# A change to a kernel

A Trainium2 kernel in raw Bass. Each change is traced through the code before it is run; then its result is given, and at the end why.

## The inputs

From the reference program:

~~~python
D_MODEL = 1024
BATCH = 1
SEQ = 256
DEPTH = 1
D_SSM = D_MODEL // 2
SSM_GROUP = 16
N_SSM_GROUPS = D_SSM // SSM_GROUP
SSM_STATE = 64
DT_MIN = 1e-3
DT_MAX = 1e-1
N_HEADS = 8
N_KV_HEADS = 2
HEAD_DIM = 64
D_ATTN = N_HEADS * HEAD_DIM
D_KV = N_KV_HEADS * HEAD_DIM
IDX_HEADS = 16
IDX_DIM = 64
TOPK = 256
Q_BLOCK = 128
ROPE_THETA = 10000.0
N_EXPERTS = 32
TOP_K_EXPERTS = 4
D_EXPERT = D_MODEL
SWIGLU_LIMIT = 7.0
SWIGLU_ALPHA = 1.702
RMS_EPS = 1e-5
NEG = -1e30
N_BRANCHES = 2
IN_SPLITS = (D_SSM, D_ATTN, D_KV, D_KV, IDX_HEADS * IDX_DIM, IDX_DIM, IDX_HEADS, D_MODEL, D_MODEL)
D_IN = sum(IN_SPLITS)
IN_OFFSETS = tuple(sum(IN_SPLITS[:i + 1]) for i in range(len(IN_SPLITS) - 1))
kernel_name = "hybrid_s5_dsa_moe_block"
~~~

The reference program's inputs, by name, type and shape:

~~~text
x: float32 [1, 256, 1024]
norm1_g: float32 [1, 1024]
w_in: float32 [1, 1024, 4432]
b_gate: float32 [1, 2, 1024]
ssm_lam_re: float32 [1, 32, 64]
ssm_lam_im: float32 [1, 32, 64]
ssm_log_dt: float32 [1, 32]
ssm_b_re: float32 [1, 32, 64, 16]
ssm_b_im: float32 [1, 32, 64, 16]
ssm_c_re: float32 [1, 32, 16, 64]
ssm_c_im: float32 [1, 32, 16, 64]
ssm_d: float32 [1, 32, 16]
w_glu: float32 [1, 512, 512]
b_glu: float32 [1, 512]
w_proj_ssm: float32 [1, 512, 1024]
w_proj_attn: float32 [1, 512, 1024]
w_out: float32 [1, 1024, 1024]
norm2_g: float32 [1, 1024]
w_router: float32 [1, 1024, 32]
b_router: float32 [1, 32]
w_moe_in: float32 [1, 32, 1024, 2048]
b_moe_in: float32 [1, 32, 2048]
w_moe_out: float32 [1, 32, 1024, 1024]
b_moe_out: float32 [1, 32, 1024]
norm_f_g: float32 [1024]
~~~

## The kernel

This version passes the check below. Parts that the changes do not touch are left out, as marked.

~~~python
import math
from contextlib import ExitStack
import numpy as np
import concourse.bass as bass
from concourse import mybir
P = 128
T = 256
TT = T // P
D = 1024
KD = D // P
DS = 512
KS = DS // P
G, PS, H = 32, 64, 16
NCH = G * PS // P
NH, NKV, HD = 8, 2, 64
IH, ID = 16, 64
NSEL = min(256, T // 4)
NE, TOPE, F = 32, 4, 1024
KF = F // P
LIMIT, ALPHA = 7.0, 1.702
EPS = 1e-5
NEG = -1e30
GONE = -3e38
FAR = 1024.0
SLOTS = 64
PASSES = T // SLOTS
NX = 8
LEAD = 6
TWO_PI = 2.0 * math.pi
C_U, C_Q, C_K, C_V, C_QI, C_KI, C_WI, C_GS, C_GA, C_END = 0, 512, 1024, 1152, 1280, 2304, 2368, 2384, 3408, 4432
TOK = [(C_QI + 221 * n, min(221, C_GS - C_QI - 221 * n)) for n in range(5)] \
    + [(C_K, 256), (C_Q, 256), (C_Q + 256, 256)]
NTOK = C_GS - C_Q
TB_ID, TB_COS, TB_SIN, TB_SLOT, TB_EXP, TB_TRI, TB_ONE, TB_CAUSAL, TB_END = \
    [int(v) for v in np.cumsum([0, P, TT * 64, TT * 32, SLOTS, NE, P, P, TT * T])]
def constant_tables():
    t = np.zeros((P, TB_END), np.float32)
    t[:, TB_ID:TB_ID + P] = np.eye(P)
    inv = (np.float32(10000.0) ** (-np.arange(32, dtype=np.float32) / np.float32(32))).astype(np.float32)
    pos = np.arange(T, dtype=np.float32)
    ang = (pos[:, None] * inv[None, :]).astype(np.float32).astype(np.float64)
    cos, sin = np.cos(ang).astype(np.float32), np.sin(ang).astype(np.float32)
    for tt in range(TT):
        rows = slice(tt * P, tt * P + P)
        t[:, TB_COS + 64 * tt:TB_COS + 64 * tt + 64] = np.concatenate([cos[rows], cos[rows]], 1)
        t[:, TB_SIN + 32 * tt:TB_SIN + 32 * tt + 32] = sin[rows]
        t[:, TB_CAUSAL + T * tt:TB_CAUSAL + T * tt + T] = np.where(
            np.arange(T)[None, :] <= (tt * P + np.arange(P))[:, None], 0.0, NEG)
    t[:, TB_SLOT:TB_SLOT + SLOTS] = FAR + np.arange(SLOTS)
    t[:, TB_EXP:TB_EXP + NE] = np.arange(NE)
    t[:, TB_TRI:TB_TRI + P] = np.arange(P)[:, None] < np.arange(P)[None, :]
    t[:, TB_ONE:TB_ONE + P] = 1.0
    return t
JOBS = (["X0", "X1", "X2", "X3", "U0", "U1", "T0", "T1", "T2", "T3", "T4", "T5", "T6", "T7"]
# ... lines 55 to 58 left out
JOB = {name: n for n, name in enumerate(JOBS)}
CHUNKS = (["U0", "U1"] + [f"T{n}" for n in range(8)] + [f"S{n}" for n in range(4)] + ["A0", "GLU", "A1", "A2", "A3"]
          + ["PS0", "PS1", "PA0", "PA1"] + [f"W{n}" for n in range(4)])
CHUNK = {name: n for n, name in enumerate(CHUNKS)}
NSLOT = 4
SLOT = {name: n % NSLOT for n, name in enumerate(CHUNKS)}
def loads_until(name):
    return CHUNK[name] // NSLOT + 1
def before(name):
    return CHUNKS[CHUNK[name] - NSLOT]
def build(nc, io, out):
    fp32, i32, u32 = mybir.dt.float32, mybir.dt.int32, mybir.dt.uint32
    ALU, ACT, AX = mybir.AluOpType, mybir.ActivationFunctionType, mybir.AxisListType
    with ExitStack() as ctx:
        def sb(name, shape, dt=fp32):
            return ctx.enter_context(nc.sbuf_tensor(name, shape, dt))
        def sem(name):
            return ctx.enter_context(nc.semaphore(name))
        SW = 2048
        NW_IN, NW_OUT = KD, KF // 2
        NW = NW_IN + NW_OUT
        ring = sb("ring", [P, NW * SW])
        def early(at, *dims):
            n = int(np.prod(dims))
            v = ring[:, at:at + n]
            if len(dims) == 2:
                v = v.rearrange("p (a b) -> p a b", a=dims[0])
            return v
# ... lines 87 to 91 left out
        c_nat = [early(15360 + 512 * n, 4, P) for n in range(2)]
        gate_s, gate_a = early(16384, KD, T), early(18432, KD, T)
        prod_out = [early(18432 + n * 4 * T, 4, T) for n in range(4)]
        p_ssm = early(14336, KD, T)
        y_ssm, y_att = early(20480, KS, T), early(21504, KS, T)
        c_t = [early(23552 + 512 * n, 4, P) for n in range(2)]
        table = sb("table", [P, TB_END])
        x = sb("x", [P, TT, D])
        xs = sb("xs", [P, TT, D])
        x_t = sb("x_t", [P, KD, T])
        wbuf = sb("wbuf", [P, NSLOT, SW])
        mixed = sb("mixed", [P, KD, T])
        u_in = sb("u_in", [P, KS, T])
        b_in, b_out = [u_in[:, 2 * n:2 * n + 2, :].rearrange("p k t -> p (k t)") for n in range(2)]
        vec_rows = sb("vec_rows", [72, P])
        dt_rows = sb("dt_rows", [NCH, P])
        dt_pair = sb("dt_pair", [NCH, 2])
        vec = sb("vec", [P, 72])
        par = sb("par", [P, 24, NCH])
        stat = sb("stat", [P, 64])
        w_rout = sb("w_rout", [P, KD, NE])
        b_rout = sb("b_rout", [P, NE])
        late = sb("late", [P, 7840])
        flag = sb("flag", [1, 1], i32)
        ident = table[:, TB_ID:TB_ID + P]
        cos_t = table[:, TB_COS:TB_COS + TT * 64].rearrange("p (t d) -> p t d", t=TT)
        sin_t = table[:, TB_SIN:TB_SIN + TT * 32].rearrange("p (t d) -> p t d", t=TT)
        slot_no = table[:, TB_SLOT:TB_SLOT + SLOTS]
        exp_no = table[:, TB_EXP:TB_EXP + NE]
        tri = table[:, TB_TRI:TB_TRI + P]
        ones = table[:, TB_ONE:TB_ONE + P]
        causal = table[:, TB_CAUSAL:TB_CAUSAL + TT * T].rearrange("p (t s) -> p t s", t=TT)
        V_G1, V_G2, V_BG, V_BGLU, V_D, V_LR, V_LI = 0, 8, 16, 32, 36, 40, 56
        L_RE, L_IM = vec[:, V_LR:V_LR + NCH], vec[:, V_LI:V_LI + NCH]
        ptok = late[:, 0:TT * NTOK].rearrange("p (t n) -> p t n", t=TT)
        o = TT * NTOK
        b_t = [late[:, o + 2048 * n:o + 2048 * n + 2048].rearrange("p (j c) -> p j c", c=P) for n in range(2)]
        score = late[:, o:o + TT * T].rearrange("p (t s) -> p t s", t=TT)
# ... lines 130 to 138 left out
        logit = xs[:, :, :].rearrange("p t (h s) -> p (t h) s", s=T)
        prob_t = mixed[:, :, :].rearrange("p k t -> p (k t)")
        glu_g = prod[0]
        y_raw, y_gelu = prod[2], prod[3]
        def cut(at, n):
            return late[:, at:at + n]
        h_tok, gate_z, lin_z, sig, act = [cut(512 * n, 512) for n in range(5)]
        h_sel = cut(2560, 512).rearrange("p (j q s) -> p j q s", q=2, s=SLOTS)
        act_t = cut(3072, 512).rearrange("p (j q s) -> p j q s", q=2, s=SLOTS)
        y_tok = cut(3584, 512)
        gated = cut(4096, TT * 2 * SLOTS).rearrange("p (t q s) -> p t q s", t=TT, q=2)
        one_hot = cut(4352, TT * SLOTS).rearrange("p (t s) -> p t s", t=TT)
        chosen = cut(4480, 4 * SLOTS).rearrange("p (n s) -> p n s", n=4)
        def act_tile(k):
            return act_t[:, 2 * (k // 4) + k % 2, k // 2 % 2, :]
        place = cut(4736, TT * NE).rearrange("p (t e) -> p t e", t=TT)
        gates_two = cut(4800, TT * 2 * NE).rearrange("p (t q e) -> p t q e", t=TT, q=2)
        gates = gates_two[:, :, 0, :]
        gates_t = late[0:2 * NE, 4928:4928 + T]
        gated_t = cut(5184, 2 * T).rearrange("p (q t) -> p q t", q=2)
        rsum = cut(512, T)
        picked = cut(768, TT * NE).rearrange("p (t e) -> p t e", t=TT)
        rlog = cut(832, TT * NE).rearrange("p (t e) -> p t e", t=TT)
        top8 = cut(896, TT * 8).rearrange("p (t k) -> p t k", t=TT)
        top8i = late[:, 912:912 + TT * 8].bitcast(u32).rearrange("p (t k) -> p t k", t=TT)
        top8f = cut(928, TT * 8).rearrange("p (t k) -> p t k", t=TT)
        topw = cut(944, TT * 8).rearrange("p (t k) -> p t k", t=TT)
        hot4 = cut(960, TT * TOPE * NE).rearrange("p (t k e) -> p t k e", t=TT, k=TOPE)
        hot4w = cut(1216, TT * TOPE * NE).rearrange("p (t k e) -> p t k e", t=TT, k=TOPE)
        final = xs
        ps = ctx.enter_context(nc.psum_tensor("ps", [P, 8, 512], fp32))
        rot = [ps[:, 0, :], ps[:, 1, :]]
        extra = [wbuf[:, SLOT[f"W{n}"], :] for n in range(4)] \
            + [mixed[:, :, :].rearrange("p k t -> p (k t)"), cut(5792, SW),
               x_t[:, :, :].rearrange("p k t -> p (k t)"), x[:, :, :].rearrange("p t d -> p (t d)")]
        gfin = ring[:, 0:D]
        ident_in, tables_in, vec_in, misc_in, bnat_in, cnat_in = [sem(n) for n in (
            "ident_in", "tables_in", "vec_in", "misc_in", "bnat_in", "cnat_in")]
        x_in = [sem(f"x_in{t}") for t in range(TT)]
        spare_ok = sem("spare_ok")
        w_slot_in = [sem(f"w_slot_in{n}") for n in range(NSLOT)]
        zeroed = sem("zeroed")
        sum_sq, root, x_norm = sem("sum_sq"), sem("root"), sem("x_norm")
# ... lines 182 to 191 left out
        logit_done, logit_used, row_max, expd, prob_ok, att_done, att_out = [sem(n) for n in (
            "logit_done", "logit_used", "row_max", "expd", "prob_ok", "att_done", "att_out")]
        gated_a = sem("gated_a")
        proj_done, mixed_ok, wout_done, x1_ok = [sem(n) for n in ("proj_done", "mixed_ok", "wout_done", "x1_ok")]
        rlogit_sb = sem("rlogit_sb")
        rlogit, top_ok, top_exp, picked_ok, placed, route_ok, flag_ok, gates_tr, gates_t_ok = [sem(n) for n in (
            "rlogit", "top_ok", "top_exp", "picked_ok", "placed", "route_ok", "flag_ok", "gates_tr",
            "gates_t_ok")]
        moe_in = [sem(f"moe_in{n}") for n in range(NW)]
        extra_in = [sem(f"extra_in{n}") for n in range(NX)]
# ... lines 202 to 210 left out
        sum_open, squared, tile_ok, first_sum_ok, under_gains = sem("sum_open"), sem("squared"), sem("tile_ok"), sem("first_sum_ok"), sem("under_gains")
# ... lines 212 to 221 left out
        def chunk_view(name):
            slot = wbuf[:, SLOT[name], :]
            wide = slot.rearrange("p (k n) -> p k n", k=KD)
            deep = slot.rearrange("p (k n) -> p k n", k=KS)
            n = int(name[-1]) if name != "GLU" else 0
            if name == "GLU":
                return deep, w_glu
            if name[:2] == "PS":
                return deep, w_ps[:, :, 512 * n:512 * n + 512]
            if name[:2] == "PA":
                return deep, w_pa[:, :, 512 * n:512 * n + 512]
            if name[0] == "T":
                c, w = TOK[n]
                return wide[:, :, 0:w], w_in[:, :, c:c + w]
            c = {"U": C_U, "S": C_GS, "A": C_GA}.get(name[0])
            src = w_out if c is None else w_in
            return wide, src[:, :, (c or 0) + 256 * n:(c or 0) + 256 * n + 256]
        def chunk_arrived(eng, name):
            eng.wait_ge(w_slot_in[SLOT[name]], 16 * loads_until(name))
        def chunk_done(name):
            if name == "GLU":
                return rot_done, JOB["GLU1"] + 1
            if name[:2] == "PS":
                return rot_done, JOB[f"PS{2 * int(name[-1]) + 1}"] + 1
            if name[:2] == "PA":
                return proj_done, 2 * (int(name[-1]) + 1)
            if name[0] == "W":
                return wout_done, int(name[1]) + 1
            return rot_done, JOB[name] + 1
        def expert_chunk(e, c):
            if c < NW_IN:
                return io["w_moe_in"][bass.ds(e, 1), c * P:(c + 1) * P, :].rearrange("o p n -> p (o n)")
            r = (c - NW_IN) * 2 * P
            return io["w_moe_out"][bass.ds(e, 1), r:r + 2 * P, :].rearrange("o (k p) n -> p (o k) n", p=P)
        def ring_slot(c):
            v = ring[:, c * SW:(c + 1) * SW]
            return v if c < NW_IN else v.rearrange("p (k n) -> p k n", k=2)
        def passes(eng, one_pass):
            one_pass(0, 0)
            eng.wait_ge(flag_ok, 1)
            most = eng.value_load(flag[0:1, 0:1], min_val=0, max_val=T)
            with eng.Fori(1, PASSES) as c:
                with eng.If(most > c * SLOTS):
                    one_pass(c, c * NE)
                eng.end_ifs()
        def split(n):
            return NCH if n < 32 else 10
        block = ctx.enter_context(nc.Block())
        @block.sync
        def _(sp):
            sp.dma_start(x[:, 0, :], io["x"][0:P, :]).then_inc(x_in[0], 16)
            for at, src, n in vector_rows:
                sp.dma_start(vec_rows[at:at + n, :], src.rearrange("(r c) -> r c", c=P)).then_inc(vec_in, 16)
            sp.dma_start(dt_pair[:, :], io["ssm_log_dt"].rearrange("(j g) -> j g", g=2)).then_inc(vec_in, 16)
            def load(name):
                if CHUNK[name] >= NSLOT:
                    sp.wait_ge(*chunk_done(before(name)))
                dst, src = chunk_view(name)
                sp.dma_start(dst, src).then_inc(w_slot_in[SLOT[name]], 16)
            load("U0")
            load("U1")
            sp.wait_ge(zeroed, 4)
            for n, name in enumerate(("ssm_b_re", "ssm_b_im")):
                src = io[name].rearrange("(j two) p h -> two p j h", two=2)
                for q in range(2):
                    dst = b_nat[n][64 * q:64 * q + 64].rearrange("p a (b two h) -> p two (a b) h", two=2, h=H)
                    sp.dma_start(dst[:, q], src[q]).then_inc(bnat_in, 16)
            for n, name in enumerate(("ssm_c_re", "ssm_c_im")):
                src = io[name].rearrange("(a b) h p -> b h a p", b=8)
                for b in range(8):
                    q = b % 2
                    sp.dma_start(c_nat[n][16 * b:16 * b + 16, :, 64 * q:64 * q + 64], src[b]).then_inc(cnat_in, 16)
            sp.dma_start(w_rout[:, :, :], io["w_router"].rearrange("(k p) e -> p k e", p=P)).then_inc(misc_in, 16)
            sp.dma_start(b_rout[:, :], io["b_router"].unsqueeze(0).to_broadcast([P, NE])).then_inc(misc_in, 16)
            def load_first(slots):
                for n in slots:
                    sp.dma_start(ring_slot(n), expert_chunk(0, n)).then_inc(moe_in[n], 16)
            for name in CHUNKS[2:CHUNK["A3"]]:
                load(name)
            sp.wait_ge(scanned, 8)
            load_first((0, 1, 2, 3, 6))
            for name in CHUNKS[CHUNK["A3"]:CHUNK["W2"]]:
                load(name)
            sp.wait_ge(rot_free, JOB["GLU1"] + 1)
            sp.wait_ge(y_ssm_ok, 1)
            load_first((4, 5))
            load("W2")
            load("W3")
            sp.wait_ge(mixed_ok, 4)
            load_first(range(7, NW))
            for n in range(4):
                sp.dma_start(b_in[NE * n:NE * n + NE], io["b_moe_in"][:, 512 * n:512 * n + 512]).then_inc(b_in_in, 16)
            for n in range(2):
                sp.dma_start(b_out[NE * n:NE * n + NE], io["b_moe_out"][:, 512 * n:512 * n + 512]).then_inc(
                    b_out_in, 16)
            for n, done in enumerate(((wout_done, 1), (wout_done, 2), (wout_done, 3), (wout_done, 4),
                                      (wout_done, 4), (att_done, 2), (rlogit, 1), (x_norm, 2 * TT))):
                sp.wait_ge(*done)
                if n == NX - 1:
                    sp.wait_ge(sum_open, 1)
                sp.dma_start(extra[n], expert_chunk(1, n)).then_inc(extra_in[n], 16)
            def one_pass(c, first):
                def load_chunk(e, n, odd):
                    sp.wait_ge(chunk_used, (e + first - (2 if n < NX else 1)) * NW + n + 1)
                    dst, done = (extra[n], extra_in[n]) if odd and n < NX else (ring_slot(n), moe_in[n])
                    sp.dma_start(dst, expert_chunk(e, n)).then_inc(done, 16)
                if isinstance(c, int):
                    for e in range(2, LEAD + 1):
                        for n in range(NX):
                            load_chunk(e, n, e % 2)
                        for n in range(NX, NW):
                            load_chunk(e - 1, n, (e - 1) % 2)
                    for n in range(NX, NW):
                        load_chunk(LEAD, n, 0)
                    for n in range(NW):
                        load_chunk(LEAD + 1, n, 1)
                with sp.Fori(LEAD // 2 + 1 if isinstance(c, int) else 0, NE // 2) as m:
                    for odd in range(2):
                        for n in range(NW):
                            load_chunk(2 * m + odd, n, odd)
            passes(sp, one_pass)
            sp.dma_start(gfin, io["norm_f_g"].unsqueeze(0).to_broadcast([P, D])).then_inc(gfin_in, 16)
            for t in range(TT):
                sp.wait_ge(out_ready[t], 1)
                sp.dma_start(out[t * P:(t + 1) * P, :], final[:, t, :]).then_inc(stored, 16)
            sp.wait_ge(stored, 16 * TT)
        @block.gpsimd
        def _(gp):
            chain = [0]
            def link(ins):
                chain[0] += 1
                ins.then_inc(g_chain, 1)
                gp.wait_ge(g_chain, chain[0])
# ... lines 355 to 373 left out
            def rope(c, heads, job, parts=None):
                src = ptok[:, :, c - C_Q:c - C_Q + 64 * heads].rearrange("p t (h d) -> p t h d", d=64)
                a = mixed[:, :, :].rearrange("p k t -> p (k t)")[:, 0:TT * heads * 64].rearrange(
                    "p (t h d) -> p t h d", t=TT, d=64)
                b = xs[:, :, :].rearrange("p k t -> p (k t)")[:, 0:TT * heads * 64].rearrange(
                    "p (t h d) -> p t h d", t=TT, d=64)
                cb = cos_t.unsqueeze(2).to_broadcast([P, TT, heads, 64])
                sn = sin_t.unsqueeze(2).to_broadcast([P, TT, heads, 32])
                gp.wait_ge(rot_free, JOB[job] + 1)
                gp.tensor_tensor(a, src, cb, ALU.mult)
                gp.tensor_tensor(b[:, :, :, 0:32], src[:, :, :, 32:64], sn, ALU.mult)
                link(gp.tensor_tensor(b[:, :, :, 32:64], src[:, :, :, 0:32], sn, ALU.mult))
                for hs, dst in parts or [(slice(0, heads), src)]:
                    gp.tensor_tensor(dst[:, :, :, 0:32], a[:, :, hs, 0:32], b[:, :, hs, 0:32], ALU.subtract)
                    ins = gp.tensor_tensor(dst[:, :, :, 32:64], a[:, :, hs, 32:64], b[:, :, hs, 32:64], ALU.add)
                ins.then_inc(roped, 1)
                ropes[0] += 1
                gp.wait_ge(roped, ropes[0])
            ropes = [0]
            def rotated(i):
                gp.wait_ge(scanned, 2 * i + 2)
                if i:
                    gp.wait_ge(y_done, i)
                gp.tensor_tensor(xs_re, prod_out[0], prod_out[1], ALU.subtract)
                gp.tensor_tensor(xs_im, prod_out[2], prod_out[3], ALU.add).then_inc(x_state, 1)
            gp.wait_ge(c_ready, 1)
            gp.wait_ge(tables_in, 16)
            rope(C_QI, IH, "T4")
            rotated(0)
            rope(C_K, NKV, "T5")
            rotated(1)
            gp.wait_ge(bu_done, 4)
            rope(C_KI, 1, "T4", [(slice(0, 1), ki_two[:, :, n:n + 1, :]) for n in range(2)])
            rotated(2)
            qv = ptok[:, :, 0:NH * HD].rearrange("p t (h g d) -> p g t h d", g=2, d=HD)
            rope(C_Q, NH, "T7", [(slice(4 * g, 4 * g + 4), qv[:, g]) for g in range(2)])
            rotated(3)
            gp.memset(ki_t, 0.0).then_inc(zeroed, 1)
            gp.wait_ge(att_done, 2)
            gp.memset(gated_t, 0.0).then_inc(zeroed, 1)
        @block.scalar
        def _(ac):
            ac.dma_start(ident, io["tables"][:, TB_ID:TB_ID + P]).then_inc(ident_in, 16)
            ac.dma_start(x[:, 1, :], io["x"][P:2 * P, :]).then_inc(x_in[1], 16)
            ac.dma_start(table[:, TB_ID + P:], io["tables"][:, TB_ID + P:]).then_inc(tables_in, 16)
            chain = [0]
            def link(ins):
                chain[0] += 1
                ins.then_inc(a_chain, 1)
                ac.wait_ge(a_chain, chain[0])
            def squares(t):
                return ac.activation(mixed[:, 4 * t:4 * t + 4, :], x[:, t, :].rearrange("p (k s) -> p k s", k=4),
                                     ACT.Square, accum_out=stat[:, t:t + 1])
            def ready(function):
                link(ac.activation(stat[:, 61:62], stat[:, 60:61], function))
            ac.wait_ge(spare_ok, 1)
# ... lines 430 to 434 left out
            ac.wait_ge(sum_sq, 2)
            ac.activation(stat[:, 4:6], stat[:, 2:4], ACT.Sqrt).then_inc(root, 1)
            def job(name):
                ac.wait_ge(rot_done, JOB[name] + 1)
                return rot[JOB[name] % 2]
            def norm_t(name, n, gain):
                b = job(name)
                for k in (2 * n, 2 * n + 1):
                    i = ac.activation(x_t[:, k, :], b[:, (k % 2) * T:(k % 2) * T + T], ACT.Copy,
                                      scale=vec[:, gain + k:gain + k + 1])
                i.then_inc(rot_free, 1)
# ... lines 446 to 468 left out
            def gate(letter, dst, at, n):
                b = job(f"{letter}{n}")
                for m in (2 * n, 2 * n + 1):
                    i = ac.activation(dst[:, m, :], b[:, (m % 2) * T:(m % 2) * T + T], ACT.Sigmoid,
                                      bias=vec[:, at + m:at + m + 1])
                i.then_inc(rot_free, 1)
# ... lines 475 to 501 left out
            def exponentials(t):
                w = P * (t + 1)
                ac.wait_ge(row_max, t + 1)
                for h in range(NH):
                    i = ac.activation(logit[:, h, 0:w], logit[:, h, 0:w], ACT.Exp,
                                      bias=stat[:, 8 + h:9 + h], accum_out=stat[:, 16 + h:17 + h])
                i.then_inc(expd, 1)
            def attended(t):
                for n in range(2 * (t + 1)):
                    b = job(f"P{t}_{n}")
                    ac.activation(prob_t[:, 512 * n:512 * n + 512], b, ACT.Copy).then_inc(rot_free, 1)
                ac.wait_ge(att_done, t + 1)
                ac.activation(y_att[:, :, t * P:t * P + P], ps[:, 2 + t, :].rearrange("p (k t) -> p k t", k=KS),
                              ACT.Copy).then_inc(att_out, 1)
# ... lines 516 to 556 left out
            def one_pass(c, first):
                def gathered_rows(j):
                    ac.wait_ge(gathered, j + 1)
                    ac.activation(h_tok, ps[:, 3, :], ACT.Copy).then_inc(h_tok_ok, 1)
                def body(j, tail=False):
                    ac.wait_ge(z_gate, j + 1)
                    ac.activation(sig, gate_z, ACT.Sigmoid, scale=ALPHA).then_inc(sig_ok, 1)
                    if not tail:
                        gathered_rows(j + 1)
                    ac.wait_ge(act_trans, j + 1)
                    ac.activation(act_t, ps[:, 0, :].rearrange("p (j q s) -> p j q s", q=2, s=SLOTS),
                                  ACT.Copy).then_inc(act_t_ok, 1)
                    ac.wait_ge(chunk_used, j * NW + NW)
                    ac.activation(y_tok, ps[:, 2, :], ACT.Copy).then_inc(y_tok_ok, 1)
                gathered_rows(first)
                body(first)
                with ac.Fori(1, NE - 1) as e:
                    body(e + first)
                body(first + NE - 1, tail=True)
            passes(ac, one_pass)
            for n, bank_free in enumerate(((tile_ok, 1), (under_gains, 1), (sum_ok, 1), (under_gains, 3))):
                ac.wait_ge(*bank_free)
                ac.activation(late[:, 512 * n:512 * n + 512], ps[:, 4 + n, :], ACT.Square,
                              accum_out=stat[:, 48 + n:49 + n]).then_inc(squared if n < 3 else sum_sq, 1)
            ac.wait_ge(sum_sq, 6)
            ac.activation(stat[:, 4:6], stat[:, 2:4], ACT.Sqrt).then_inc(root, 1)
            ac.wait_ge(rstd_ok, 2)
            ac.wait_ge(under_gains, 4)
            ac.activation(final[:, 1, :], final[:, 1, :], ACT.Copy, scale=stat[:, 7:8]).then_inc(out_ready[1], 1)
        @block.vector
        def _(ve):
            chain = [0]
            def link(ins):
                chain[0] += 1
                ins.then_inc(v_chain, 1)
                ve.wait_ge(v_chain, chain[0])
            def tt(out_, a, b, op):
                return ve.tensor_tensor(out_, a, b, op)
            def rstd(n, done):
                ve.wait_ge(sum_sq, 2 * n + 1)
                ve.tensor_scalar(stat[:, 2:4], stat[:, 0:2], 1.0 / D, EPS, ALU.mult, ALU.add).then_inc(sum_sq, 1)
                ve.wait_ge(root, n + 1)
                ve.reciprocal(stat[:, 6:8], stat[:, 4:6]).then_inc(done, 1)
                ve.wait_ge(done, max(n, 1))
            rstd(0, first_rstd)
            for t in range(TT):
                ve.tensor_scalar(xs[:, t, :], x[:, t, :], stat[:, 6 + t:7 + t], None, ALU.mult).then_inc(x_norm, 1)
            ve.wait_ge(vec_in, 16 * 8)
            ve.tensor_copy(dt_rows[:, :].rearrange("j (g p) -> j g p", g=2),
                           dt_pair[:, :].unsqueeze(2).to_broadcast([NCH, 2, PS])).then_inc(small_free, 1)
            ve.wait_ge(small_free, 1)
            ve.wait_ge(small_t, 1)
            ve.tensor_copy(vec[:, :], ps[:, 7, 0:72])
            ve.tensor_copy(par[:, 0, :], ps[:, 7, 128:128 + NCH]).then_inc(small_free, 1)
            ve.wait_ge(small_free, 2)
            ve.wait_ge(tables_in, 16)
            pr = lambda n: par[:, n, :]
            DT, LRDT, MAG, ANG, RED, SIN_, HALF, COS = 0, 1, 2, 3, 4, 5, 6, 7
            ve.wait_ge(par_s, 1)
            link(tt(pr(LRDT), L_RE, pr(DT), ALU.mult))
            link(tt(pr(ANG), L_IM, pr(DT), ALU.mult))
            magic = 12582912.0
# ... lines 619 to 767 left out
            def probabilities(t):
                w = P * (t + 1)
                ve.wait_ge(expd, t + 1)
                link(ve.reciprocal(stat[:, 32:40], stat[:, 16:24]))
                tt(logit[:, :, 0:w], logit[:, :, 0:w],
                   stat[:, 32:40].unsqueeze(2).to_broadcast([P, NH, w]), ALU.mult).then_inc(prob_ok, 1)
# ... lines 774 to 837 left out
            def gates_out():
                ve.wait_ge(gates_tr, 1)
                link(ve.tensor_reduce(stat[0:1, 44:45], ps[0:1, 2, T:T + NE], AX.X, ALU.max))
                ve.tensor_copy(flag[:, :], stat[0:1, 44:45]).then_inc(flag_ok, 1)
                ve.tensor_copy(gates_t, ps[0:2 * NE, 2, 0:T]).then_inc(gates_t_ok, 1)
# ... lines 843 to 848 left out
                def column(v, e):
                    return v[:, :, bass.ds(e, 1)].to_broadcast([P, TT, SLOTS])
                slots = slot_no.unsqueeze(1).to_broadcast([P, TT, SLOTS])
                def choose(e):
                    tt(one_hot, slots, column(place, e), ALU.is_equal).then_inc(hot_ok, 1)
                def pick_bias(e):
                    ve.tensor_copy(chosen, ident.rearrange("p (n e) -> p n e", n=4)[:, :, bass.ds(e, 1)].to_broadcast(
                        [P, 4, SLOTS])).then_inc(chosen_ok, 1)
                def take(j):
                    ve.wait_ge(h_trans, j + 1)
                    tt(h_sel, ps[:, 3, :].rearrange("p (j q s) -> p j q s", q=2, s=SLOTS),
                       vec[:, V_G2:V_G2 + KD].rearrange("p (q j) -> p j q", q=2).unsqueeze(3).to_broadcast(
                           [P, 4, 2, SLOTS]), ALU.mult).then_inc(h_sel_ok, 1)
                def weigh(j, e):
                    for q in range(2):
                        ins = tt(gated[:, :, q], slots, column(place, e), ALU.is_equal)
                    ins.then_inc(gated_eq, 1)
                    ve.wait_ge(gated_eq, j + 1)
                    for q in range(2):
                        ins = tt(gated[:, :, q], gated[:, :, q], column(gates, e), ALU.mult)
                    ins.then_inc(gated_ok, 1)
                def body(j, e, tail=False):
                    if not tail:
                        choose(e + 1)
                    ve.wait_ge(chunk_used, j * NW + NW_IN)
                    z = ps[:, 0:2, :].rearrange("p b (c g) -> p g (b c)", g=2)
                    ve.tensor_scalar(gate_z, z[:, 0], LIMIT, None, ALU.min).then_inc(z_gate, 1)
                    ve.tensor_scalar(lin_z, z[:, 1], LIMIT, -LIMIT, ALU.min, ALU.max).then_inc(z_lin, 1)
                    ve.wait_ge(z_lin, j + 1)
                    ve.scalar_tensor_tensor(act, lin_z, 1.0, gate_z, ALU.add, ALU.mult).then_inc(z_prod, 1)
                    ve.wait_ge(z_prod, j + 1)
                    ve.wait_ge(sig_ok, j + 1)
                    tt(act, act, sig, ALU.mult).then_inc(act_ok, 1)
                    weigh(j, e)
                    if not tail:
                        pick_bias(e + 1)
                        take(j + 1)
                    ve.wait_ge(gated_trans, j + 1)
                    for q in range(2):
                        r = slice(64 * q, 64 * q + SLOTS)
                        ins = ve.tensor_copy(gated_t[r, q, :], ps[r, 1, 0:T])
                    ins.then_inc(gated_t_ok, 1)
# ... lines 891 to 920 left out
        def _(pe):
            def job(name):
                n = JOB[name]
                if n >= 2:
                    pe.wait_ge(rot_free, n - 1)
                return rot[n % 2]
            def keep_busy(n, bank):
                for _ in range(n):
                    pe.matmul(ps[:, bank, 0:T], idle_w, idle_x, start=True, stop=True)
# ... lines 930 to 937 left out
            def norm_t(name, n, src):
                b = job(name)
                for k in (2 * n, 2 * n + 1):
                    for t in range(TT):
                        i = pe.transpose(b[:, (k % 2) * T + t * P:(k % 2) * T + t * P + P],
                                         src[:, t, k * P:k * P + P], ident)
                i.then_inc(rot_done, 1)
# ... lines 945 to 948 left out
            def feature_job(name, src, kt, first_m, slot):
                b = job(name)
                for m in range(2):
                    for k in range(kt):
                        i = pe.matmul(b[:, m * T:m * T + T], slot[:, k, (first_m + m) * P:(first_m + m + 1) * P],
                                      src[:, k, :], start=(k == 0), stop=(k == kt - 1))
                i.then_inc(rot_done, 1)
# ... lines 956 to 965 left out
            for n in range(2):
                for a in range(4):
                    i = pe.transpose(ps[:, 6 + n, a * P:a * P + P], c_nat[n][:, a, :], ident)
            i.then_inc(small_t, 1)
            chunk_arrived(pe, "U1")
            feature_job("U1", x_t, KD, 0, chunk_view("U1")[0])
            pe.wait_ge(tables_in, 16)
            def bu(i):
                if i == 0:
                    pe.wait_ge(b_ready, 1)
                    pe.wait_ge(c_ready, 1)
                    pe.wait_ge(rot_free, JOB["U1"] + 1)
                else:
                    pe.wait_ge(bu_used, i)
                for n in range(2):
                    for a in range(4):
                        ins = pe.matmul(ps[:, 4 + 2 * n + a // 2, (a % 2) * T:(a % 2) * T + T],
                                        b_t[n][:, 4 * i + a, :], u_in[:, i, :], start=True, stop=True)
                ins.then_inc(bu_done, 1)
            def y_out(i):
                pe.wait_ge(x_state, i + 1)
                for n, v in enumerate((xs_re, xs_im)):
                    for a in range(4):
                        ins = pe.matmul(ps[32 * a:32 * a + 32, 2 + i // 2, (i % 2) * T:(i % 2) * T + T],
                                        c_t[n][:, i, 32 * a:32 * a + 32], v[:, a, :], start=(n == 0), stop=(n == 1))
                ins.then_inc(y_done, 1)
# ... lines 992 to 1001 left out
            def gate_job(letter, n):
                chunk_arrived(pe, f"{letter}{n}")
                feature_job(f"{letter}{n}", x_t, KD, 0, chunk_view(f"{letter}{n}")[0])
# ... lines 1005 to 1022 left out
            def trans_job(name, cols_of):
                b = job(name)
                for n, c in enumerate(cols_of):
                    for t in range(TT):
                        i = pe.transpose(b[:, n * T + t * P:n * T + t * P + P], c(t), ident)
                i.then_inc(rot_done, 1)
# ... lines 1029 to 1052 left out
            def logits(t):
                w = P * (t + 1)
                if t:
                    pe.wait_ge(row_max, t)
                for h in range(NH // 2):
                    i = pe.matmul(ps[:, 4 + h, :].rearrange("p (n s) -> p n s", n=2)[:, :, 0:w],
                                  q_t[:, h, t * P:t * P + P], k_t[:, :, 0:w], start=True, stop=True)
                i.then_inc(logit_done, 1)
# ... lines 1061 to 1143 left out
            def gates_turned():
                pe.wait_ge(route_ok, 1)
                for t in range(TT):
                    pe.transpose(ps[0:2 * NE, 2, t * P:t * P + P], gates_two[:, t].rearrange("p q e -> p (q e)"), ident)
                pe.matmul(ps[:, 2, T:T + NE], ones, picked[:, 0, :], start=True, stop=False)
                pe.matmul(ps[:, 2, T:T + NE], ones, picked[:, 1, :], start=False, stop=True).then_inc(gates_tr, 1)
            def one_pass(c, first):
                def gather(j):
                    pe.wait_ge(hot_ok, j + 1)
                    for t in range(TT):
                        for q in range(2):
                            i = pe.matmul(ps[64 * q:64 * q + SLOTS, 3, :], one_hot[:, t, :],
                                          xs[:, t, 512 * q:512 * q + 512], start=(t == 0), stop=(t == TT - 1))
                    i.then_inc(gathered, 1)
                def gather_t(j):
                    pe.wait_ge(h_tok_ok, j + 1)
                    for n in range(4):
                        i = pe.transpose(ps[:, 3, n * P:n * P + P], h_tok[:, n * P:n * P + P], ident)
                    i.then_inc(h_trans, 1)
                def scatter(j, done=None):
                    pe.wait_ge(y_tok_ok, j + 1)
                    for t in range(TT):
                        for q in range(2):
                            i = pe.matmul(ps[:, 4 + 2 * t + q, :], gated_t[:, q, t * P:t * P + P], y_tok,
                                          start=False, stop=False, skip_group_check=True)
                        if done is not None and t == 0:
                            i.then_inc(done, 1)
                def body(j, pair, odd, head=False, tail=False):
                    pe.wait_ge(h_sel_ok, j + 1)
                    if not head:
                        pe.wait_ge(gated_t_ok, j)
                    for k in range(KD):
                        if k >= NX:
                            pe.wait_ge(moe_in[k], 16 * j + 16)
                        elif odd:
                            pe.wait_ge(extra_in[k], 16 * pair + 16)
                        else:
                            pe.wait_ge(moe_in[k], 16 * pair + 16)
                        w = extra[k] if odd and k < NX else ring[:, k * SW:(k + 1) * SW]
                        for n in range(4):
                            r = slice(64 * (n % 2), 64 * (n % 2) + SLOTS)
                            i = pe.matmul(ps[r, n // 2, :], h_sel[:, k % 4, k // 4, :], w[:, 512 * n:512 * n + 512],
                                          start=(k == 0), stop=(k == KD - 1))
                        i.then_inc(chunk_used, 1)
                        if k == 0:
                            if head and isinstance(c, int):
                                pe.wait_ge(b_in_in, 16 * 4)
                            pe.wait_ge(chosen_ok, j + 1)
                            for n in range(4):
                                r = slice(64 * (n % 2), 64 * (n % 2) + SLOTS)
                                pe.matmul(ps[r, n // 2, :], chosen[:, n, :], b_in, start=False, stop=False)
                        if tail and isinstance(c, int) and k < 2 * TT:
                            if k == 0:
                                pe.wait_ge(gates_t_ok, 1)
                                pe.wait_ge(b_out_in, 16 * 2)
                            t, q = k // 2, k % 2
                            r = slice(NE * q, NE * q + NE)
                            pe.matmul(ps[:, 4 + k, :], gates_t[r, t * P:t * P + P], b_out[r, :], start=False,
                                      stop=False, skip_group_check=True)
                    if not head:
                        scatter(j - 1)
                    if not tail:
                        gather(j + 1)
                    pe.wait_ge(act_ok, j + 1)
                    for n in range(4):
                        i = pe.transpose(ps[:, 0, n * P:n * P + P], act[:, n * P:n * P + P], ident)
                    i.then_inc(act_trans, 1)
                    pe.wait_ge(gated_ok, j + 1)
                    for t in range(TT):
                        i = pe.transpose(ps[:, 1, t * P:t * P + P], gated[:, t].rearrange("p q s -> p (q s)"), ident)
                    i.then_inc(gated_trans, 1)
                    if not tail:
                        gather_t(j + 1)
                    pe.wait_ge(act_t_ok, j + 1)
                    for k in range(KF):
                        c_ = NW_IN + k // 2
                        if k % 2 == 0:
                            pe.wait_ge(moe_in[c_], 16 * j + 16)
                        w = ring[:, c_ * SW + (k % 2) * D:c_ * SW + (k % 2) * D + D]
                        for q in range(2):
                            i = pe.matmul(ps[64 * q:64 * q + SLOTS, 2, :], act_tile(k), w[:, 512 * q:512 * q + 512],
                                          start=(k == 0), stop=(k == KF - 1))
                        if k % 2:
                            i.then_inc(chunk_used, 1)
                if isinstance(c, int):
                    pe.wait_ge(x_norm, 2 * TT)
                gather(first)
                gather_t(first)
# ... lines 1232 to 1246 left out
_INS = ["x", "norm1_g", "w_in", "b_gate", "ssm_lam_re", "ssm_lam_im", "ssm_log_dt", "ssm_b_re", "ssm_b_im",
        "ssm_c_re", "ssm_c_im", "ssm_d", "w_glu", "b_glu", "w_proj_ssm", "w_proj_attn", "w_out", "norm2_g",
        "w_router", "b_router", "w_moe_in", "b_moe_in", "w_moe_out", "b_moe_out", "norm_f_g"]
_FLAT = {"norm1_g", "b_gate", "ssm_lam_re", "ssm_lam_im", "ssm_log_dt", "ssm_d", "b_glu", "norm2_g", "b_router",
         "norm_f_g"}
def kernel(**inputs):
# ... lines 1253 to 1255 left out
    arrays, io = {}, {}
    for name in _INS + ["tables"]:
# ... lines 1258 to 1266 left out
        io[name] = nc.dram_tensor(f"in_{name}", a.shape, mybir.dt.from_np(a.dtype), kind="ExternalInput").ap()
    out = nc.dram_tensor("out_0", (T, D), mybir.dt.float32, kind="ExternalOutput").ap()
# ... lines 1269 to 1272 left out
~~~

## The check

Each version is built for the chip and then run in the instruction-level simulator with its race detector on. The run must end, and the outputs must be finite and agree with the reference within bounds. A version can fail by a data race, a semaphore race, a deadlock, NaN or inf, wrong values, a read of memory that it has not written, or a refusal by the build. The simulator fills memory that was never written with NaN and refuses most reads of bytes that still belong to an earlier tile.

## Change 1, to the kernel above

~~~diff
--- before.py
+++ after.py
@@ -24,15 +24,16 @@
 FAR = 1024.0
 SLOTS = 64
 PASSES = T // SLOTS
-NX = 8
+NX = 9
 LEAD = 6
 TWO_PI = 2.0 * math.pi
 C_U, C_Q, C_K, C_V, C_QI, C_KI, C_WI, C_GS, C_GA, C_END = 0, 512, 1024, 1152, 1280, 2304, 2368, 2384, 3408, 4432
 TOK = [(C_QI + 221 * n, min(221, C_GS - C_QI - 221 * n)) for n in range(5)] \
     + [(C_K, 256), (C_Q, 256), (C_Q + 256, 256)]
 NTOK = C_GS - C_Q
-TB_ID, TB_COS, TB_SIN, TB_SLOT, TB_EXP, TB_TRI, TB_ONE, TB_CAUSAL, TB_END = \
-    [int(v) for v in np.cumsum([0, P, TT * 64, TT * 32, SLOTS, NE, P, P, TT * T])]
+TB_COS, TB_SIN, TB_CAUSAL, TB_ID, TB_SLOT, TB_EXP, TB_TRI, TB_ONE, TB_END = \
+    [int(v) for v in np.cumsum([0, TT * 64, TT * 32, TT * T, P, SLOTS, NE, P, P])]
+MIX_TABLES = TB_ID
 def constant_tables():
     t = np.zeros((P, TB_END), np.float32)
     t[:, TB_ID:TB_ID + P] = np.eye(P)
@@ -95,7 +96,7 @@
         p_ssm = early(14336, KD, T)
         y_ssm, y_att = early(20480, KS, T), early(21504, KS, T)
         c_t = [early(23552 + 512 * n, 4, P) for n in range(2)]
-        table = sb("table", [P, TB_END])
+        table = sb("table", [P, TB_END - MIX_TABLES])
         x = sb("x", [P, TT, D])
         xs = sb("xs", [P, TT, D])
         x_t = sb("x_t", [P, KD, T])
@@ -109,18 +110,24 @@
         vec = sb("vec", [P, 72])
         par = sb("par", [P, 24, NCH])
         stat = sb("stat", [P, 64])
-        w_rout = sb("w_rout", [P, KD, NE])
-        b_rout = sb("b_rout", [P, NE])
-        late = sb("late", [P, 7840])
+        LATE = TT * NTOK + 2 * NCH * P
+        ROUT = LATE + MIX_TABLES
+        late = sb("late", [P, ROUT + (KD + 1) * NE])
+        w_rout = late[:, ROUT:ROUT + KD * NE].rearrange("p (k e) -> p k e", k=KD)
+        b_rout = late[:, ROUT + KD * NE:ROUT + (KD + 1) * NE]
         flag = sb("flag", [1, 1], i32)
-        ident = table[:, TB_ID:TB_ID + P]
-        cos_t = table[:, TB_COS:TB_COS + TT * 64].rearrange("p (t d) -> p t d", t=TT)
-        sin_t = table[:, TB_SIN:TB_SIN + TT * 32].rearrange("p (t d) -> p t d", t=TT)
-        slot_no = table[:, TB_SLOT:TB_SLOT + SLOTS]
-        exp_no = table[:, TB_EXP:TB_EXP + NE]
-        tri = table[:, TB_TRI:TB_TRI + P]
-        ones = table[:, TB_ONE:TB_ONE + P]
-        causal = table[:, TB_CAUSAL:TB_CAUSAL + TT * T].rearrange("p (t s) -> p t s", t=TT)
+        def constants(at, n):
+            return table[:, at - MIX_TABLES:at - MIX_TABLES + n]
+        def mixers_constants(at, n):
+            return late[:, LATE + at:LATE + at + n]
+        ident = constants(TB_ID, P)
+        slot_no = constants(TB_SLOT, SLOTS)
+        exp_no = constants(TB_EXP, NE)
+        tri = constants(TB_TRI, P)
+        ones = constants(TB_ONE, P)
+        cos_t = mixers_constants(TB_COS, TT * 64).rearrange("p (t d) -> p t d", t=TT)
+        sin_t = mixers_constants(TB_SIN, TT * 32).rearrange("p (t d) -> p t d", t=TT)
+        causal = mixers_constants(TB_CAUSAL, TT * T).rearrange("p (t s) -> p t s", t=TT)
         V_G1, V_G2, V_BG, V_BGLU, V_D, V_LR, V_LI = 0, 8, 16, 32, 36, 40, 56
         L_RE, L_IM = vec[:, V_LR:V_LR + NCH], vec[:, V_LI:V_LI + NCH]
         ptok = late[:, 0:TT * NTOK].rearrange("p (t n) -> p t n", t=TT)
@@ -142,20 +149,21 @@
         y_raw, y_gelu = prod[2], prod[3]
         def cut(at, n):
             return late[:, at:at + n]
-        h_tok, gate_z, lin_z, sig, act = [cut(512 * n, 512) for n in range(5)]
-        h_sel = cut(2560, 512).rearrange("p (j q s) -> p j q s", q=2, s=SLOTS)
-        act_t = cut(3072, 512).rearrange("p (j q s) -> p j q s", q=2, s=SLOTS)
-        y_tok = cut(3584, 512)
-        gated = cut(4096, TT * 2 * SLOTS).rearrange("p (t q s) -> p t q s", t=TT, q=2)
-        one_hot = cut(4352, TT * SLOTS).rearrange("p (t s) -> p t s", t=TT)
-        chosen = cut(4480, 4 * SLOTS).rearrange("p (n s) -> p n s", n=4)
+        h_tok, gate_z, lin_z, sig = [cut(512 * n, 512) for n in range(4)]
+        act = lin_z
+        h_sel = cut(2048, 512).rearrange("p (j q s) -> p j q s", q=2, s=SLOTS)
+        act_t = cut(2560, 512).rearrange("p (j q s) -> p j q s", q=2, s=SLOTS)
+        y_tok = h_tok
+        gated = cut(3072, TT * 2 * SLOTS).rearrange("p (t q s) -> p t q s", t=TT, q=2)
+        one_hot = cut(3328, TT * SLOTS).rearrange("p (t s) -> p t s", t=TT)
+        chosen = cut(3456, 4 * SLOTS).rearrange("p (n s) -> p n s", n=4)
         def act_tile(k):
             return act_t[:, 2 * (k // 4) + k % 2, k // 2 % 2, :]
-        place = cut(4736, TT * NE).rearrange("p (t e) -> p t e", t=TT)
-        gates_two = cut(4800, TT * 2 * NE).rearrange("p (t q e) -> p t q e", t=TT, q=2)
+        place = cut(3712, TT * NE).rearrange("p (t e) -> p t e", t=TT)
+        gates_two = cut(3776, TT * 2 * NE).rearrange("p (t q e) -> p t q e", t=TT, q=2)
         gates = gates_two[:, :, 0, :]
-        gates_t = late[0:2 * NE, 4928:4928 + T]
-        gated_t = cut(5184, 2 * T).rearrange("p (q t) -> p q t", q=2)
+        gates_t = late[0:2 * NE, 3904:3904 + T]
+        gated_t = cut(4160, 2 * T).rearrange("p (q t) -> p q t", q=2)
         rsum = cut(512, T)
         picked = cut(768, TT * NE).rearrange("p (t e) -> p t e", t=TT)
         rlog = cut(832, TT * NE).rearrange("p (t e) -> p t e", t=TT)
@@ -169,8 +177,9 @@
         ps = ctx.enter_context(nc.psum_tensor("ps", [P, 8, 512], fp32))
         rot = [ps[:, 0, :], ps[:, 1, :]]
         extra = [wbuf[:, SLOT[f"W{n}"], :] for n in range(4)] \
-            + [mixed[:, :, :].rearrange("p k t -> p (k t)"), cut(5792, SW),
-               x_t[:, :, :].rearrange("p k t -> p (k t)"), x[:, :, :].rearrange("p t d -> p (t d)")]
+            + [cut(4672, SW), mixed[:, :, :].rearrange("p k t -> p (k t)"),
+               x_t[:, :, :].rearrange("p k t -> p (k t)"), x[:, :, :].rearrange("p t d -> p (t d)"),
+               cut(4672 + SW, SW)]
         gfin = ring[:, 0:D]
         ident_in, tables_in, vec_in, misc_in, bnat_in, cnat_in = [sem(n) for n in (
             "ident_in", "tables_in", "vec_in", "misc_in", "bnat_in", "cnat_in")]
@@ -253,17 +262,22 @@
                 return io["w_moe_in"][bass.ds(e, 1), c * P:(c + 1) * P, :].rearrange("o p n -> p (o n)")
             r = (c - NW_IN) * 2 * P
             return io["w_moe_out"][bass.ds(e, 1), r:r + 2 * P, :].rearrange("o (k p) n -> p (o k) n", p=P)
+        def shaped(v, c):
+            return v if c < NW_IN else v.rearrange("p (k n) -> p k n", k=2)
         def ring_slot(c):
-            v = ring[:, c * SW:(c + 1) * SW]
-            return v if c < NW_IN else v.rearrange("p (k n) -> p k n", k=2)
+            return shaped(ring[:, c * SW:(c + 1) * SW], c)
+        def extra_place(c):
+            return shaped(extra[c], c)
         def passes(eng, one_pass):
             one_pass(0, 0)
             eng.wait_ge(flag_ok, 1)
             most = eng.value_load(flag[0:1, 0:1], min_val=0, max_val=T)
-            with eng.Fori(1, PASSES) as c:
-                with eng.If(most > c * SLOTS):
-                    one_pass(c, c * NE)
-                eng.end_ifs()
+            with eng.If(most > SLOTS):
+                with eng.Fori(1, PASSES) as c:
+                    with eng.If(most > c * SLOTS):
+                        one_pass(c, c * NE)
+                    eng.end_ifs()
+            eng.end_ifs()
         def split(n):
             return NCH if n < 32 else 10
         block = ctx.enter_context(nc.Block())
@@ -305,6 +319,8 @@
             sp.wait_ge(rot_free, JOB["GLU1"] + 1)
             sp.wait_ge(y_ssm_ok, 1)
             load_first((4, 5))
+            sp.wait_ge(att_done, 2)
+            sp.dma_start(extra_place(4), expert_chunk(1, 4)).then_inc(extra_in[4], 16)
             load("W2")
             load("W3")
             sp.wait_ge(mixed_ok, 4)
@@ -314,16 +330,16 @@
             for n in range(2):
                 sp.dma_start(b_out[NE * n:NE * n + NE], io["b_moe_out"][:, 512 * n:512 * n + 512]).then_inc(
                     b_out_in, 16)
-            for n, done in enumerate(((wout_done, 1), (wout_done, 2), (wout_done, 3), (wout_done, 4),
-                                      (wout_done, 4), (att_done, 2), (rlogit, 1), (x_norm, 2 * TT))):
+            for n, done in ((0, (wout_done, 1)), (1, (wout_done, 2)), (2, (wout_done, 3)), (3, (wout_done, 4)),
+                            (5, (wout_done, 4)), (6, (rlogit, 1)), (8, (top_ok, 1)), (7, (sum_open, 1))):
                 sp.wait_ge(*done)
-                if n == NX - 1:
-                    sp.wait_ge(sum_open, 1)
-                sp.dma_start(extra[n], expert_chunk(1, n)).then_inc(extra_in[n], 16)
+                if n == 7:
+                    sp.wait_ge(x_norm, 2 * TT)
+                sp.dma_start(extra_place(n), expert_chunk(1, n)).then_inc(extra_in[n], 16)
             def one_pass(c, first):
                 def load_chunk(e, n, odd):
                     sp.wait_ge(chunk_used, (e + first - (2 if n < NX else 1)) * NW + n + 1)
-                    dst, done = (extra[n], extra_in[n]) if odd and n < NX else (ring_slot(n), moe_in[n])
+                    dst, done = (extra_place(n), extra_in[n]) if odd and n < NX else (ring_slot(n), moe_in[n])
                     sp.dma_start(dst, expert_chunk(e, n)).then_inc(done, 16)
                 if isinstance(c, int):
                     for e in range(2, LEAD + 1):
@@ -397,7 +413,7 @@
                 gp.tensor_tensor(xs_re, prod_out[0], prod_out[1], ALU.subtract)
                 gp.tensor_tensor(xs_im, prod_out[2], prod_out[3], ALU.add).then_inc(x_state, 1)
             gp.wait_ge(c_ready, 1)
-            gp.wait_ge(tables_in, 16)
+            gp.wait_ge(tables_in, 32)
             rope(C_QI, IH, "T4")
             rotated(0)
             rope(C_K, NKV, "T5")
@@ -415,7 +431,8 @@
         def _(ac):
             ac.dma_start(ident, io["tables"][:, TB_ID:TB_ID + P]).then_inc(ident_in, 16)
             ac.dma_start(x[:, 1, :], io["x"][P:2 * P, :]).then_inc(x_in[1], 16)
-            ac.dma_start(table[:, TB_ID + P:], io["tables"][:, TB_ID + P:]).then_inc(tables_in, 16)
+            ac.dma_start(mixers_constants(0, MIX_TABLES), io["tables"][:, 0:MIX_TABLES]).then_inc(tables_in, 16)
+            ac.dma_start(constants(TB_SLOT, TB_END - TB_SLOT), io["tables"][:, TB_SLOT:]).then_inc(tables_in, 16)
             chain = [0]
             def link(ins):
                 chain[0] += 1
@@ -574,9 +591,10 @@
                     body(e + first)
                 body(first + NE - 1, tail=True)
             passes(ac, one_pass)
+            ready(ACT.Sqrt)
             for n, bank_free in enumerate(((tile_ok, 1), (under_gains, 1), (sum_ok, 1), (under_gains, 3))):
                 ac.wait_ge(*bank_free)
-                ac.activation(late[:, 512 * n:512 * n + 512], ps[:, 4 + n, :], ACT.Square,
+                ac.activation(late[:, 512 * n + 512:512 * n + 1024], ps[:, 4 + n, :], ACT.Square,
                               accum_out=stat[:, 48 + n:49 + n]).then_inc(squared if n < 3 else sum_sq, 1)
             ac.wait_ge(sum_sq, 6)
             ac.activation(stat[:, 4:6], stat[:, 2:4], ACT.Sqrt).then_inc(root, 1)
@@ -609,7 +627,7 @@
             ve.tensor_copy(vec[:, :], ps[:, 7, 0:72])
             ve.tensor_copy(par[:, 0, :], ps[:, 7, 128:128 + NCH]).then_inc(small_free, 1)
             ve.wait_ge(small_free, 2)
-            ve.wait_ge(tables_in, 16)
+            ve.wait_ge(tables_in, 32)
             pr = lambda n: par[:, n, :]
             DT, LRDT, MAG, ANG, RED, SIN_, HALF, COS = 0, 1, 2, 3, 4, 5, 6, 7
             ve.wait_ge(par_s, 1)
@@ -969,7 +987,7 @@
             i.then_inc(small_t, 1)
             chunk_arrived(pe, "U1")
             feature_job("U1", x_t, KD, 0, chunk_view("U1")[0])
-            pe.wait_ge(tables_in, 16)
+            pe.wait_ge(tables_in, 32)
             def bu(i):
                 if i == 0:
                     pe.wait_ge(b_ready, 1)
@@ -1169,17 +1187,19 @@
                         if done is not None and t == 0:
                             i.then_inc(done, 1)
                 def body(j, pair, odd, head=False, tail=False):
-                    pe.wait_ge(h_sel_ok, j + 1)
-                    if not head:
-                        pe.wait_ge(gated_t_ok, j)
-                    for k in range(KD):
+                    def weights(k):
                         if k >= NX:
                             pe.wait_ge(moe_in[k], 16 * j + 16)
                         elif odd:
                             pe.wait_ge(extra_in[k], 16 * pair + 16)
                         else:
                             pe.wait_ge(moe_in[k], 16 * pair + 16)
-                        w = extra[k] if odd and k < NX else ring[:, k * SW:(k + 1) * SW]
+                        return extra[k] if odd and k < NX else ring[:, k * SW:(k + 1) * SW]
+                    pe.wait_ge(h_sel_ok, j + 1)
+                    if not head:
+                        pe.wait_ge(gated_t_ok, j)
+                    for k in range(KD):
+                        w = weights(k)
                         for n in range(4):
                             r = slice(64 * (n % 2), 64 * (n % 2) + SLOTS)
                             i = pe.matmul(ps[r, n // 2, :], h_sel[:, k % 4, k // 4, :], w[:, 512 * n:512 * n + 512],
@@ -1218,8 +1238,8 @@
                     for k in range(KF):
                         c_ = NW_IN + k // 2
                         if k % 2 == 0:
-                            pe.wait_ge(moe_in[c_], 16 * j + 16)
-                        w = ring[:, c_ * SW + (k % 2) * D:c_ * SW + (k % 2) * D + D]
+                            two = weights(c_)
+                        w = two[:, (k % 2) * D:(k % 2) * D + D]
                         for q in range(2):
                             i = pe.matmul(ps[64 * q:64 * q + SLOTS, 2, :], act_tile(k), w[:, 512 * q:512 * q + 512],
                                           start=(k == 0), stop=(k == KF - 1))
~~~

### Trace

1. The diff in its order.
   - `NX` 8→9. The `TB_` order is changed and `MIX_TABLES = TB_ID` added. `table` shrinks. `late` grows and holds cos/sin/causal, `w_rout` and `b_rout`.
   - The MoE cuts move down. `act = lin_z`, `y_tok = h_tok`.
   - `extra` has nine entries. `shaped`/`extra_place` are new. `passes` gains an outer `If`.
   - SP loads `extra[4]` early after `att_done` 2, and the expert-1 list is reordered.
   - `tables_in` gets two DMAs and waits of 32. ACT gains `ready(ACT.Sqrt)`, and its final squares move by 512.
   - PE gains `weights(k)`, also for the down projection.

2. Constants. The cumsum gives COS 0, SIN 128, CAUSAL 192, ID 704, SLOT 832, EXP 896, TRI 928, ONE 1056, END 1184. `table` is 480 wide. `ident` is columns 0..128, filled from tables 704..832. The second DMA fills 128..480 from 832..1184, 352 columns on both sides. `mixers_constants(0, 704)` fills late 7840..8544. All columns have a writer.

3. Space. NTOK is 1872, so LATE = 3744 + 4096 = 7840, ROUT = 8544 and late = 8832. Growth is 992 words; `table` loses 704, and the router tensors lose 288. The net is zero bytes.

4. `tables_in`. Can a wait be met by a partial mix of the two DMAs? The printed waits on gp, ve and pe all ask for 32, the full total, so only both completions meet them. A hidden wait of 16 cannot be excluded, but none is printed.

5. Overlap in late at load time. `b_t` spans 3744..7840, constants 7840..8544, `w_rout` 8544..8800, `b_rout` 8800..8832. The early tenants are disjoint.
   `extra[4]` is 4672..6720 and `extra[8]` is 6720..8768, which covers causal and 224 words of `w_rout`. Is `w_rout` still read? SP waits `(rlogit, 1)` for entry 6 before it reaches entry 8, then `(top_ok, 1)`. The router matmuls end at `rlogit`, the condition that also frees their other operand `x_t`. `b_rout` starts at 8800, beyond 8768. This closes.

6. `extra[4]` at 4672 after `att_done` 2, with `y_ssm_ok` and GLU1 already waited. The old `extra[5]` at 5792..7840 used `att_done` 2, and the old `gated_t` at 5184..5696 was cleared after it. The words 4672..5184 and 5696..5792 are new for this time. The views of lines 130 to 138 are left out. Attention operands are consumed by PE before the increment, and the skill page on TensorE says matmuls complete in program order. New MoE cuts end at 4672: one_hot 3328, chosen 3456, place 3712, gates_two 3776, gates_t 3904, gated_t 4160..4672. None touches `extra[4]`. `gated_t` is cleared after `att_done` 2, when `score` at 3744..4256 has served.

7. Can the added SP wait deadlock? `load("W2")` needs `before("W2")` = PA0, that is `proj_done` 2, a projection of the attention output. W0 and W1 and all earlier chunks are issued before the wait. Attention needs none of W2, W3 or experts. No cycle.

8. Expert-1 list: 0,1,2,3,5,6,8,7 plus early 4, each `extra_in` once. `extra[5]` is `mixed` under `wout_done` 4, as the old entry 4. `extra[7]` is `x` under `sum_open` and `x_norm`. `top_ok` needs only routing, which uses no expert weights, so SP proceeds.

9. Loader counts with NX = 9, NW = 12. Expert 2 chunk 8 waits 0*12 + 9 = 9, which is chunk 8 of expert 0 used, and goes to the ring. Expert 1 chunk 9 waits 10. Expert 6 chunk 9 waits 5*12 + 10 = 70. Expert 7 chunk 8 goes to extra and waits 69, expert 5's use. Expert 31 chunk 8 waits 29*12 + 9 = 357, chunk 11 waits 372. A later pass with first = 32: expert 0 chunk 8 waits 30*12 + 9, its last ring use. PE's `chunk_used` rises in chunk order 0..11, so each count names the intended reader.
   PE side: `moe_in[8]` holds 16 for expert 0 and `weights(8)` waits 16*pair + 16; odd experts wait `extra_in[8]`. Chunks 9..11 still wait 16*j + 16. The call lines with `pair` are left out, but chunks 0..7 use the same value. The flat slices match `shaped(..., k=2)`: row k%2 at (k%2)*1024.

10. `y_tok = h_tok`. ACT in body j writes h_tok for j+1, later y_tok for j. Is the first content read before the overwrite? PE does `gather_t(j + 1)` before the down projection, and ACT waits `chunk_used >= j * NW + NW`, incremented by that projection's last matmul. TensorE's in-order completion closes it.
   The reverse: y_tok(j) is read by `scatter(j)` in body j+1, ahead of `gather(j + 2)`. ACT waits `gathered` j+3 before it writes h_tok for j+2. For j = 0: scatter(0), then gather(2), then gathered 3. At j = 31 no h_tok write follows in the pass. The pass-end scatter lines are left out; the head of a new pass skips it, so it belongs to the previous end, before the next gather.

11. `act = lin_z`. The fused op reads and writes the same elements after `z_lin` and has no shifted overlap. The next write to lin_z waits `chunk_used` (j+1)*12 + 8, after PE transposed act(j). For j = 0 that is 20, beyond act_trans 1. Closed.

12. Final squares write late 512..2560: gate_z, lin_z, sig, h_sel. The last scatter may still read y_tok at 0..512, which the shift avoids, and gated_t at 4160. h_sel was last read by expert 31's up projection; ACT has passed `chunk_used` for all of expert 31. sig and gate_z reads by ve precede `act_ok`, which PE took before those increments. Ordered.

13. Router temporaries at 512..1472 keep their places. The moved h_sel at 2048..2560 and act_t at 2560..3072 lie above them. `ready(ACT.Sqrt)` uses stat 60 and 61 and one linear `a_chain` step outside every loop. The accumulators are 48..51. No clash.

14. `passes`: every engine evaluates `most > SLOTS` from the same flag, so the skip agrees. When most ≤ 64 no inner pass would have run. The nested `end_ifs` calls each follow their own `If`; how the builder pairs them is not shown.

15. Weighing. No printed fault is found. The riskiest access is the `y_tok`/`h_tok` alias, closed by `ac.wait_ge(chunk_used, j * NW + NW)` and by `gathered`. What remains is hidden tenants of late 4672..5792, hidden `table` uses or waits, and the nested `If`. The forecast is a pass, with a data race as the likeliest alternative.

Verdict before the run: it passes the check (chance of passing: 77 in 100).

### Result

The version passed the check.

## Why change 1 passed

A near version failed with a data race:

~~~text
RaceCondition: Single-core race (core 0)
WRITE(late) without proper synchronization with prior op READ(late) which is PE instruction #2915, but this WRITE is only synchronized with PE instructions through #2913.
Prior Instruction I-3475 :  PE Matmult out=[dt.float32@ps_set+3584:[[4096, 128], [1, 512]]] in=[dt.float32@late_set:[[8832, 128], [1, 512]], dt.float32@late_set+4544:[[8832, 128], [1, 128]]] start_tensor_calc=False stop_tensor_calc=False tile_size=(128, 128) tile_position=(0, 0) 
[cut]
~~~

From that version to this one:

~~~diff
--- before.py
+++ after.py
@@ -595,5 +595,5 @@
             for n, bank_free in enumerate(((tile_ok, 1), (under_gains, 1), (sum_ok, 1), (under_gains, 3))):
                 ac.wait_ge(*bank_free)
-                ac.activation(late[:, 512 * n:512 * n + 512], ps[:, 4 + n, :], ACT.Square,
+                ac.activation(late[:, 512 * n + 512:512 * n + 1024], ps[:, 4 + n, :], ACT.Square,
                               accum_out=stat[:, 48 + n:49 + n]).then_inc(squared if n < 3 else sum_sq, 1)
             ac.wait_ge(sum_sq, 6)
~~~

The place most easily broken is the end of the MoE, where `y_tok = h_tok` moves PE's scatter operand to words 0..512 of `late`. ACT's final squares used to start at `late[:, 512 * n:512 * n + 512]`, which with the old `y_tok` at 3584 touched nothing the scatter reads. Now the first square would land on `y_tok`.

The semaphore does not protect it. Inside `scatter`, `if done is not None and t == 0:` raises `done` after the t = 0 matmuls, so a bank can be freed while the t = 1 matmuls still read `y_tok`.

The message fits that. The reader's output at 3584 is bank 7. Its inputs are `late` at 0, which is `y_tok`, and 4544 = 4160 + 256 + 128, which is `gated_t` with q = 1, t = 1. The write is ordered only through PE #2913, likely the last t = 0 matmul, while the read is #2915. The message does not name the writer; likely it is the n = 0 square behind `tile_ok`.

`late[:, 512 * n + 512:512 * n + 1024]` writes 512..2560 instead: `gate_z`, `lin_z`, `sig`, `h_sel`, whose readers finish before ACT gets there. The rule, from the code and the message: an increment covers only the matmuls up to the one that carries it.

During the expert loop the alias is held by `ac.wait_ge(chunk_used, j * NW + NW)` and `gathered`.

On a chip. No chip run of this version is shown, and a pass in the simulator leaves that open.

The trace in hindsight. The forecast was right. Step 12 decided it: it saw that "The last scatter may still read y_tok at 0..512, which the shift avoids", exactly the near version's race. Steps 10 and 11 close the two aliases inside the loop.

Step 6 is false in "The words 4672..5184 and 5696..5792 are new for this time". The old load of 5792..7840 stood behind `(wout_done, 4)` on SP, so 5792..6720 is new for this earlier time too; the range is 5696..6720.

Step 6 rested on left-out views, step 10 on left-out pass-end lines, and step 14 left the builder's pairing open. The pass settles that the nested `If` builds and that the simulator found no conflict with hidden tenants or `tables_in` waits; it does not show that an inner pass ran.

To carry over. When a change aliases a matmul operand onto a buffer reused as scratch at the kernel's tail, check which matmul carries the increment that frees the scratch writer, and whether later matmuls still read the operand.
